# A change to a kernel

A Trainium2 kernel in Tile for eight cores. Each change is traced through the code before it is run; then its result is given, and at the end why.

## The inputs

From the reference program:

~~~python
D_MODEL = 1024
BATCH = 1
SEQ = 256
DEPTH = 2
N_MIXERS = 3
D_HEAD = 64
ROT_DIM = D_HEAD // 4
ROPE_THETA = 500000.0
D_FF = 2816
PLE_DIM = 256
RMS_EPS = 1e-6
NEG_INF = -1e30
N_NORMS = 8
A_PAIRS = ((128, 1), (512, 4), (2048, 16))
A_HEADS = 8
A_BLOCK = 64
B_HEADS = 16
B_KV_HEADS = 4
B_RADIUS = 128
B_BLOCK = 128
C_HEADS = 16
GRID_W = 64
NA_ROWS = 8
NA_COLS = 16
NA_QC = 16
NA_KC = 2 * NA_QC
kernel_name = "hybrid_dilated_swa_natten_macaron"
_drawn_inputs = setup_float32
def setup_float32(seed: int = 0) -> dict:
    key = jax.random.key(0)
    ks = jax.random.split(key, 16)
    f32 = jnp.float32
    def dense(k, shape, fan_in):
        return jax.random.normal(k, shape, f32) * (fan_in ** -0.5)
    n_a = len(range(0, DEPTH, N_MIXERS))
    n_b = len(range(1, DEPTH, N_MIXERS))
    n_c = len(range(2, DEPTH, N_MIXERS))
    ng = len(A_PAIRS)
    return {
        "x": jax.random.normal(ks[0], (BATCH, SEQ, D_MODEL), f32),
        "p": jax.random.normal(ks[1], (DEPTH, BATCH, SEQ, PLE_DIM), f32),
        "norm_g": 1.0 + 0.02 * jax.random.normal(ks[2], (DEPTH, N_NORMS, D_MODEL), f32),
        "ffn_wi": dense(ks[3], (DEPTH, 2, D_MODEL, 2 * D_FF), D_MODEL),
        "ffn_wo": dense(ks[4], (DEPTH, 2, D_FF, D_MODEL), D_FF),
        "ple_proj": dense(ks[5], (DEPTH, PLE_DIM, D_MODEL), PLE_DIM),
        "ple_gate": dense(ks[6], (DEPTH, D_MODEL, D_MODEL), D_MODEL),
        "a_wqkv": dense(ks[7], (n_a, D_MODEL, 3 * ng * A_HEADS * D_HEAD), D_MODEL),
        "a_wo": dense(ks[8], (n_a, A_HEADS * D_HEAD, D_MODEL), A_HEADS * D_HEAD),
        "b_wqkv": dense(ks[9], (n_b, D_MODEL, (B_HEADS + 2 * B_KV_HEADS) * D_HEAD), D_MODEL),
        "b_wo": dense(ks[10], (n_b, B_HEADS * D_HEAD, D_MODEL), B_HEADS * D_HEAD),
        "b_sink": 0.5 * jax.random.normal(ks[11], (n_b, B_HEADS), f32),
        "c_wqkv": dense(ks[12], (n_c, D_MODEL, 3 * C_HEADS * D_HEAD), D_MODEL),
        "c_wo": dense(ks[13], (n_c, C_HEADS * D_HEAD, D_MODEL), C_HEADS * D_HEAD),
        "c_rpb": 0.1 * jax.random.normal(ks[14], (n_c, C_HEADS, 2 * NA_ROWS - 1, 2 * NA_COLS - 1), f32),
    }
def setup_float32(seed=0):
    import zlib
    import numpy as np
    out = dict(_drawn_inputs(seed))
    spreads = {}
    factors = {'b_sink': 8.0}
    for name, (base, spread) in spreads.items():
        noise = np.random.default_rng([zlib.crc32(name.encode()), seed]).standard_normal(out[name].shape)
        drawn = base * np.exp(spread * noise) if base else spread * noise
        out[name] = __import__('jax').numpy.asarray(drawn.astype(out[name].dtype))
    for name, factor in factors.items():
        out[name] = (out[name] * factor).astype(out[name].dtype)
    return out
def setup_inputs():
    return {k: jnp.asarray(v).astype(jnp.bfloat16) for k, v in setup_float32(0).items()}
~~~

## The kernel

This version passes the check below. Lines that stand in the diff are not repeated here, as marked.

~~~python
import numpy as np
import concourse.bass as bass
from concourse import mybir
BF = mybir.dt.bfloat16
F32 = mybir.dt.float32
ACT = mybir.ActivationFunctionType
ALU = mybir.AluOpType
AX = mybir.AxisListType
D = 1024
FFC = 352
EPS = 1e-6
NEG = -1e30
FT = ((0, 128), (128, 128), (256, 96))
def input_shard_spec():
    return {}
def _positions():
    t = np.zeros((2, 128), np.int64)
    for h in range(2):
        for r in range(8):
            for i in range(16):
                t[h, r * 16 + i] = 16 * i + 2 * r + h
    return t
def _consts():
    import ml_dtypes
    pos = _positions()
    inv = 500000.0 ** (-np.arange(0, 16, 2, dtype=np.float32) / 16)
    rope = np.zeros((128, 2, 2, 16), np.float32)
    for h in range(2):
        ang = pos[h].astype(np.float32)[:, None] * inv[None, :].astype(np.float32)
        c, s = np.cos(ang), np.sin(ang)
        rope[:, h, 0, 0:8] = c
        rope[:, h, 0, 8:16] = c
        rope[:, h, 1, 0:8] = -s
        rope[:, h, 1, 8:16] = s
    ma = np.zeros((128, 2, 512), np.float32)
    mb = np.zeros((128, 2, 512), np.float32)
    for h in range(2):
        q = pos[h][:, None]
        for kt in range(2):
            k = pos[kt][None, :]
            ma[:, h, kt * 128:(kt + 1) * 128] = np.where(np.abs(q - k) <= 64, 0, NEG)
            vb = np.where(np.abs(q - k) <= 128, 0, NEG)
            mb[:, h, kt * 128:(kt + 1) * 128] = vb
            mb[:, h, 256 + kt * 128:256 + (kt + 1) * 128] = vb
        k = pos[h][None, :]
        ma[:, h, 256:384] = np.where((q % 4) == (k % 4), 0, NEG)
        ma[:, h, 384:512] = np.where((q % 16) == (k % 16), 0, NEG)
    cst = np.concatenate(
        [np.eye(128, dtype=np.float32), ma.reshape(128, -1), mb.reshape(128, -1)], axis=1
    ).astype(ml_dtypes.bfloat16)
    return cst, rope.reshape(128, 64)
def kernel(tc, ins, outs):
    nc = tc.nc
    out = outs[0]
    cst_np, rope_np = _consts()
    cst_d = nc.inline_tensor(cst_np, name="cstb")
    rope_d = nc.inline_tensor(rope_np, name="ropef")
    pid = nc.sync.partition_id()
    off = pid * 2
    ET = mybir.EngineType
    with (
        tc.sbuf_pool(name="w", bufs=1) as wp,
        tc.sbuf_pool(name="a", bufs=1) as ap,
        tc.sbuf_pool(name="s", bufs=3) as sp,
        tc.psum_pool(name="p", bufs=8) as pp,
    ):
        gate_on = [None]
        def ld(t, src):
            i = nc.sync.dma_start(out=t, in_=src)
            if gate_on[0] is not None:
                tc.add_manual_dep(i.ins, gate_on[0].ins.name,
                                  mybir.DependencyInfo(mybir.DependencyClass.Sync, mybir.DependencyReason.DATA),
                                  reason="spread the weight loads")
            return i
# ... lines 75 to 81 stand in the diff
        ones = wp.tile([128, 128], BF, name="ones")
# ... lines 83 to 102 stand in the diff
            wo[l][f] = wp.tile([128, 3, D], BF, name=f"wo{l}{f}", tag=f"wo{j}")
            for j, (o, n) in enumerate(FT):
                ld(wo[l][f][0:n, j, :], ins["ffn_wo"][l, f, bass.ds(pid * FFC + o, n), :])
        load_wi(0, 0)
        for h in range(2):
            ld(xo[h][:], xr[bass.ds(off + h, 1)].rearrange("o i d -> (o i) d"))
        load_wo(0, 0)
        ld(rope[:].rearrange("p a b c -> p (a b c)"), rope_d[:, :])
        aqkv = wp.tile([128, 8, 576], BF, name="aqkv", tag="aqkv")
        aw = ins["a_wqkv"][0].rearrange("(k p) (j c) -> p k j c", p=128, c=512)
        awo = wp.tile([128, 4, D], BF, name="awo", tag="awo")
        bw_ = {}
        po = [[ap.tile([16, 256], BF, name=f"po{l}{h}") for h in range(2)] for l in range(2)]
        pr = ins["p"].rearrange("l o (i r) c -> l r (o i) c", i=16)
        snk = ap.tile([128, 2], BF, name="snk")
        pg = [None, None]
        pj = [None, None]
        def load_aqkv(j0, j1):
            for j in range(j0, j1):
                ld(aqkv[:, :, j * 64:(j + 1) * 64], aw[:, :, j, bass.ds(pid * 64, 64)])
# ... lines 123 to 130 stand in the diff
            pj[l] = wp.tile([128, 2, D], BF, name=f"pj{l}", tag="pj")
            ld(pj[l][:], ins["ple_proj"][l].rearrange("(k p) d -> p k d", p=128))
        def load_pg(l, q):
            if q == 0:
                pg[l] = wp.tile([128, 8, D], BF, name=f"pg{l}", tag="pg")
            src = ins["ple_gate"][l].rearrange("(k p) d -> p k d", p=128)
            ld(pg[l][:, q * 4:q * 4 + 4, :], src[:, q * 4:q * 4 + 4, :])
        def load_bqkv():
            bqkv = wp.tile([128, 8, 256], BF, name="bqkv", tag="aqkv")
            bw = ins["b_wqkv"][0].rearrange("(k p) c -> p k c", p=128)
            ld(bqkv[:, :, 0:128], bw[:, :, bass.ds(pid * 128, 128)])
            ld(bqkv[:, :, 128:192], bw[:, :, bass.ds((pid // 2) * 64 + 1024, 64)])
            ld(bqkv[:, :, 192:256], bw[:, :, bass.ds((pid // 2) * 64 + 1280, 64)])
            bw_["qkv"] = bqkv
        def load_bwo(q):
# ... lines 146 to 165 stand in the diff
            fs = LOADS.pop(key, None)
            if fs:
                gate_on[0] = inst
# ... lines 169 to 174 stand in the diff
        gT = ap.tile([128, 8, 16], F32, name="gT")
# ... lines 176 to 182 stand in the diff
        ao_t = {(k, h): ap.tile([128, 8, 16], BF, name=f"ao{k}{h}") for k in range(2) for h in range(2)}
        shared = [t[:] for t in (*ag_t.values(), *aa_t.values(), *ao_t.values())]
        def setup_g():
            gps = ps(BF)
            for d in range(8):
                nc.tensor.transpose(gps[:, d * 16:(d + 1) * 16], gn[:, d * 128:(d + 1) * 128], ident[0:16, 0:16])
            nc.vector.tensor_copy(gT[:].rearrange("p a b -> p (a b)"), gps[:, 0:128])
            for j in (1, 5, 9, 13):
                nc.vector.tensor_scalar(gT[:, :, j], gT[:, :, j], 0.5, None, ALU.mult)
        def setup_x(h):
            sq = sp.tile([128, D], BF, name="sqx", tag="snd")
            ss = sp.tile([128, 1], F32, name="ssx")
            nc.scalar.activation(sq[:], xt[h][:], ACT.Square, accum_out=ss[:])
            nc.scalar.activation(ss[:], ss[:], ACT.Ln, scale=1.0 / D, bias=EPS)
            nc.scalar.activation(ss[:], ss[:], ACT.Exp, scale=-0.5)
            xn = sp.tile([128, D], BF, name="xn", tag="snd")
            nc.vector.tensor_scalar(xn[:], xt[h][:], ss[:], None, ALU.mult)
            return xn
        def setup_hn(h, xn):
            p2 = ps(BF)
# ... lines 203 to 213 stand in the diff
                nc.tensor.transpose(p_[:, d * 16:(d + 1) * 16], xo[h][:, d * 128:(d + 1) * 128], ident[0:16, 0:16])
            nc.vector.tensor_copy(hT[h][:].rearrange("p a b -> p (a b)"), p_[:, 0:128])
        def rstd(sq):
            p_ = ps()
            for d in range(8):
                nc.tensor.matmul(p_[:, 0:16], ones[:], sq[:, d, :], start=(d == 0), stop=(d == 7))
            r = sp.tile([128, 16], F32, name="rstd")
            nc.scalar.activation(r[:], p_[:, 0:16], ACT.Ln, bias=EPS)
            nc.scalar.activation(r[:], r[:], ACT.Exp, scale=-0.5)
            return r[:].unsqueeze(1).to_broadcast([128, 8, 16])
        def square(src):
            sq = sp.tile([128, 8, 16], BF, name="sq")
            nc.scalar.activation(sq[:], src, ACT.Square)
            return sq
        def gain(y, g):
            yg = sp.tile([128, 8, 16], F32, name="yg")
            nc.vector.tensor_tensor(yg[:], y, g, ALU.mult)
            return yg
        def sigmoid_den(u):
            nc.vector.tensor_scalar(u, u, 1e19, 1.0, ALU.min, ALU.add)
            nc.scalar.activation(u, u, ACT.Ln)
            nc.scalar.activation(u, u, ACT.Exp, scale=-1.0)
        kA = ap.tile([128, 2, 128], BF, name="kA")
        kB = ap.tile([128, 2, 128], BF, name="kB")
        vA = [ap.tile([128, 3, 2, 64], BF, name=f"vA{h}") for h in range(2)]
        vB = [ap.tile([128, 64], BF, name=f"vB{h}") for h in range(2)]
        sk = ap.tile([128, 2], F32, name="sk")
        nsk = ap.tile([128, 2], F32, name="nsk")
        with tc.collective(replica_groups=[list(range(8))], shared_outs=shared, sems=NS) as cc:
            sems = list(cc.sems)
            def allgather(dst, src):
                s = sems.pop(0)
                inc = cc.remote_dma_broadcast_einops(
                    dst[:].rearrange("p r d i -> p r (d i)"), src[:].rearrange("p d i -> p (d i)"),
                    remote_sem=s, repeat="R p f -> S p R f")
                cc.wait_inc(s, inc, acquire=[dst[:]])
            def alltoall(dst, src):
                s = sems.pop(0)
                inc = cc.remote_dma_broadcast_einops(dst, src, remote_sem=s, rearrange="R p S f -> S p R f")
# ... lines 253 to 296 stand in the diff
                alltoall(rcv[:].rearrange("p r d i -> p r (d i)"), snd[:].rearrange("p r d i -> p r (d i)"))
# ... lines 298 to 305 stand in the diff
                yg = gain(y, G(l, n))
                yield
                r = rstd(sq)
                nc.vector.tensor_tensor(yg[:], yg[:], r, ALU.mult)
                nc.vector.tensor_tensor(hT[h][:], hT[h][:], yg[:], ALU.add)
                if l == 1 and n == 7:
                    return
                sq = square(hT[h][:])
                n2 = (l * 8 + n + 1)
                hg = gain(hT[h][:], G(n2 // 8, n2 % 8))
                yield
                r = rstd(sq)
                hn = sp.tile([128, 8, 16], BF, name="hn")
                nc.vector.tensor_tensor(hn[:], hg[:], r, ALU.mult)
                res.append(hn)
            def rope_units(h, src, dst, n):
                cb = rope[:, h, 0, :].unsqueeze(1).to_broadcast([128, n, 16])
                sb = rope[:, h, 1, :].unsqueeze(1).to_broadcast([128, n, 16])
                t1 = sp.tile([128, 6, 16], F32, name="t1")
                t2 = sp.tile([128, 6, 16], F32, name="t2")
                nc.scalar.activation(dst[:, :, 16:64], src[:, :, 16:64], ACT.Copy)
                nc.vector.tensor_tensor(t1[:, 0:n, :], src[:, :, 0:16], cb, ALU.mult)
                nc.vector.tensor_tensor(t2[:, 0:n, 0:8], src[:, :, 8:16], sb[:, :, 0:8], ALU.mult)
                nc.vector.tensor_tensor(t2[:, 0:n, 8:16], src[:, :, 0:8], sb[:, :, 8:16], ALU.mult)
                nc.vector.tensor_tensor(dst[:, :, 0:16], t1[:, 0:n, :], t2[:, 0:n, :], ALU.add)
            def regroup(hn):
                t = sp.tile([128, 8, 128], BF, name="hr", tag="hr", bufs=2)
                for q in range(2):
                    nc.vector.tensor_copy(t[:, q * 4:q * 4 + 4, :].rearrange("p d (r i) -> p d r i", r=8),
                                          hn[:, :, q * 4:q * 4 + 4, :].rearrange("p r d i -> p d r i"))
                return t
            def softmax(s, nh, sink, P, di):
                w = 512 // nh
                nm = sp.tile([128, 2], F32, name="nm")
                den = sp.tile([128, 2], F32, name="den")
                nc.vector.tensor_reduce(nm[:, 0:nh], s[:].rearrange("p (g k) -> p g k", g=nh), AX.X, ALU.max, negate=True)
                if sink:
                    nc.vector.tensor_tensor(nm[:], nm[:], nsk[:], ALU.min)
                for g in range(nh):
                    nc.scalar.activation(P[:, g * w:(g + 1) * w], s[:, g * w:(g + 1) * w], ACT.Exp,
                                         bias=nm[:, g:g + 1], accum_out=den[:, g:g + 1])
                if sink:
                    es = sp.tile([128, 2], F32, name="es")
                    nc.vector.tensor_tensor(es[:], nm[:], sk[:], ALU.add)
                    nc.scalar.activation(es[:], es[:], ACT.Exp)
                    nc.vector.tensor_tensor(den[:], den[:], es[:], ALU.add)
                nc.vector.reciprocal(den[:, 0:nh], den[:, 0:nh])
                for g in range(nh):
                    nc.vector.tensor_scalar(di[:, g, :], ident, den[:, g:g + 1], None, ALU.mult)
            def transpose_p(P, di, nh):
                tp = ps()
                for k in range(4):
                    nc.tensor.matmul(tp[:, k * 128:(k + 1) * 128], P[:, k * 128:(k + 1) * 128], di[:, k * nh // 4, :], start=True, stop=True)
                PT = sp.tile([128, 4, 128], BF, name="PT")
                pf = PT[:].rearrange("p a b -> p (a b)")
                nc.vector.tensor_copy(pf[:, 0:256], tp[:, 0:256])
                nc.scalar.activation(pf[:, 256:512], tp[:, 256:512], ACT.Copy)
                return PT
            def mixer_a(h, hnr):
                hn = regroup(hnr)
                pq, pv = ps(), ps()
                for d in range(8):
                    mm = nc.tensor.matmul(pq[:, 0:384], hn[:, d, :], aqkv[:, d, 0:384], start=(d == 0), stop=(d == 7))
                    if d == 0:
                        gate(("m1", 0, h), mm)
                for d in range(8):
                    nc.tensor.matmul(pv[:, 0:192], hn[:, d, :], aqkv[:, d, 384:576], start=(d == 0), stop=(d == 7))
                qk = sp.tile([128, 6, 64], BF, name="qk")
                rope_units(h, pq[:, 0:384].rearrange("p (u c) -> p u c", u=6), qk[:], 6)
                pvv = pv[:, 0:192].rearrange("p (a b) -> p a b", a=3)
                nc.vector.tensor_copy(vA[h][:], pvv.unsqueeze(2).to_broadcast([128, 3, 2, 64]))
                yield
                tp = ps(BF)
                qf = qk[:].rearrange("p a b -> p (a b)")
                nc.tensor.transpose(tp[:, 0:128], qf[:, 0:128], ident)
                nc.tensor.transpose(tp[:, 128:256], qf[:, 192:320], ident)
                nc.tensor.transpose(tp[0:64, 256:384], qf[:, 128:192], ident)
                nc.tensor.transpose(tp[0:64, 384:512], qf[:, 320:384], ident)
                nc.scalar.activation(kA[:, h, :], tp[:, 128:256], ACT.Copy)
                nc.vector.tensor_scalar(qpad[h][0:64, 0, :], tp[0:64, 0:128], 0.125, None, ALU.mult)
                nc.vector.tensor_scalar(qpad[h][64:128, 1, :], tp[64:128, 0:128], 0.125, None, ALU.mult)
                nc.vector.tensor_scalar(qpad[h][0:64, 2, :], tp[0:64, 256:384], 0.125, None, ALU.mult)
# ... lines 388 to 394 stand in the diff
                P = sp.tile([128, 512], BF, name="P")
                di = sp.tile([128, 2, 128], BF, name="di")
                softmax(s, 1, False, P, di)
                yield
                PT = transpose_p(P, di, 1)
                yield
                o = ps()
                vs = (vA[0][:, 0], vA[1][:, 0], vA[h][:, 1], vA[h][:, 2])
                for k in range(4):
                    mm = nc.tensor.matmul(o[:, 0:128], vs[k].rearrange("p a b -> p (a b)"), PT[:, k, :], start=(k == 0), stop=(k == 3))
                gate(("v", 0, h), mm)
                so = sp.tile([128, 128], BF, name="so")
                nc.vector.tensor_copy(so[:], o[:, 0:128])
                rc = ao_t[0, h]
                alltoall(rc[:], so[:].rearrange("p (s i) -> p s i", s=8))
                yield
                oc = sp.tile([128, 4, 16], BF, name="oc")
# ... lines 412 to 424 stand in the diff
                hn = regroup(hnr)
                pq = ps()
                for d in range(8):
                    mm = nc.tensor.matmul(pq[:, 0:256], hn[:, d, :], bqkv[:, d, :], start=(d == 0), stop=(d == 7))
                    if d == 0:
                        gate(("m1", 1, h), mm)
                qk = sp.tile([128, 4, 64], BF, name="qkb")
                rope_units(h, pq[:, 0:192].rearrange("p (u c) -> p u c", u=3), qk[:, 0:3, :], 3)
                nc.vector.tensor_copy(qk[:, 3, :], qk[:, 2, :])
                nc.vector.tensor_copy(vB[h][:], pq[:, 192:256])
                yield
                tp = ps(BF)
                qf = qk[:].rearrange("p a b -> p (a b)")
                nc.tensor.transpose(tp[:, 0:128], qf[:, 0:128], ident)
                nc.tensor.transpose(tp[:, 128:256], qf[:, 128:256], ident)
                nc.scalar.activation(kB[:, h, :], tp[:, 128:256], ACT.Copy)
                nc.vector.tensor_scalar(qpad[h][0:64, 0, :], tp[0:64, 0:128], 0.125, None, ALU.mult)
# ... lines 442 to 448 stand in the diff
                P = sp.tile([128, 512], BF, name="P")
                di = sp.tile([128, 2, 128], BF, name="di")
                softmax(s, 2, True, P, di)
                yield
                PT = transpose_p(P, di, 2)
                yield
                o = ps()
                for j in range(2):
                    for k in range(2):
                        mm = nc.tensor.matmul(o[j * 64:(j + 1) * 64, 0:128], vB[k][:], PT[:, j * 2 + k, :], start=(k == 0), stop=(k == 1))
                gate(("v", 1, h), mm)
                so = sp.tile([128, 128], BF, name="so")
                nc.vector.tensor_copy(so[:], o[:, 0:128])
# ... lines 462 to 468 stand in the diff
                for k in range(2):
                    nc.tensor.transpose(tp[:, k * 16:(k + 1) * 16], po[l][h][:, k * 128:(k + 1) * 128], ident[0:16, 0:16])
                pT = sp.tile([128, 2, 16], BF, name="pT")
                nc.vector.tensor_copy(pT[:].rearrange("p a b -> p (a b)"), tp[:, 0:32])
                e = ps()
                for d in range(8):
                    for k in range(2):
                        nc.tensor.matmul(e[:, d * 16:(d + 1) * 16], pj[l][:, k, d * 128:(d + 1) * 128], pT[:, k, :], start=(k == 0), stop=(k == 1))
                eT[l, h] = ap.tile([128, 8, 16], F32, name=f"eT{l}{h}")
                nc.vector.tensor_copy(eT[l, h][:].rearrange("p a b -> p (a b)"), e[:, 0:128])
            def ple(h, l, hn):
                z = ps()
                for d in range(8):
                    for k in range(8):
                        mm = nc.tensor.matmul(z[:, d * 16:(d + 1) * 16], pg[l][:, k, d * 128:(d + 1) * 128], hn[:, k, :], start=(k == 0), stop=(k == 7))
                        if d == 0 and k == 0:
                            gate(("q", l, h), mm)
                u = sp.tile([128, 8, 16], F32, name="uz")
                uf = u[:].rearrange("p a b -> p (a b)")
                nc.scalar.activation(uf, z[:, 0:128], ACT.Exp, scale=-1.0)
                sigmoid_den(uf)
                nc.vector.tensor_tensor(u[:], u[:], eT[l, h][:], ALU.mult)
# ... lines 491 to 500 stand in the diff
                    ak += 1
                    yield
                    y = yield from (mixer_a if l == 0 else mixer_b)(h, cur)
                    yield from norms(h, y, l, 3, res)
                    cur = ag_t[ak, h]
# ... lines 506 to 512 stand in the diff
                    yield from norms(h, y, l, 7, res)
                    if l == 0:
                        cur = ag_t[ak, h]
                        allgather(cur, res.pop())
                        ak += 1
                    yield
                hb = sp.tile([128, 8, 16], BF, name="hn")
                nc.vector.tensor_copy(hb[:], hT[h][:])
                allgather(ag_t[ak, h], hb)
                yield
                hr = regroup(ag_t[ak, h])
                p_ = ps(BF)
                for d in range(8):
                    nc.tensor.transpose(p_[:, d * 128:(d + 1) * 128], hr[:, d, :], ident)
                ob = ap.tile([128, D], BF, name=f"ob{h}", tag=f"xt{h}")
                nc.vector.tensor_copy(ob[:, 0:512], p_[:, 0:512])
                nc.scalar.activation(ob[:, 512:1024], p_[:, 512:1024], ACT.Copy)
                nc.sync.dma_start(out=o5[h, 0:4], in_=ob[0:64, :])
                nc.scalar.dma_start(out=o5[h, 4:8], in_=ob[64:128, :])
                yield
            o5 = out[0].rearrange("(i r h) d -> h r i d", i=16, r=8, h=2)
            gens = {"a": half(0), "b": half(1)}
            def run(names):
                for t in names.split():
                    who = t[0]
                    if t[1:] == "ee0" or t[1:] == "ee1":
                        ple_e(int(t[-1]), "ab".index(who))
                        continue
                    next(gens[who])
            FFN = "af0 af1 af2 ag0 ag1 bf0 bf1 as bf2 an1 bg0 an2 bg1"
            MIX = "am1 am2 bs bn1 bn2 bm1 bm2 ac bc ap bp av bv ao bo an1 bn1 an2 bn2"
            with tc.manual_schedule(engines={ET.PE, ET.Activation, ET.DVE, ET.Pool}):
                setup_g()
                xn = [setup_x(h) for h in range(2)]
                for h in range(2):
                    setup_hn(h, xn[h])
                for h in range(2):
                    setup_h(h)
                run(FFN)
                nc.vector.tensor_copy(sk[:], snk[:])
                nc.vector.tensor_scalar(nsk[:], snk[:], -1.0, None, ALU.mult)
                run(MIX)
                run("aee0 bee0")
                run(FFN)
                run("aq bs an1 bn1 an2 bn2 bq")
                run("af0 af1 bn1 af2 bn2 ag0 ag1 bf0 bf1 as bf2 an1 bg0 an2 bg1")
                run(MIX)
                run("aee1 bee1")
                run(FFN)
                run("aq bs an1 bn1 bn2 bq az bn1 bz")
                run("ax bx")
~~~

## The check

Each version is built for the chip and then run in the instruction-level simulator with its race detector on. The run must end, and the outputs must be finite and agree with the reference within bounds. A version can fail by a data race, a semaphore race, a deadlock, NaN or inf, wrong values, a read of memory that it has not written, or a refusal by the build. The simulator fills memory that was never written with NaN and refuses most reads of bytes that still belong to an earlier tile. Tile gives a tile its slot at its first write; tiles of one tag take their slots in the order in which the code first writes them, while other ready work may be reordered; a deadlock over slots is found when the kernel is built.

## Change 1, to the kernel above

~~~diff
--- before.py
+++ after.py
@@ -75,7 +75,6 @@
         def ps(dtype=F32):
             n = 512 if dtype == F32 else 1024
             return pp.tile([128, n], dtype, name="ps", tag="ps")
-        nc.scalar.preload_act_table_set("natural_log_exp_and_others")
         cst = wp.tile([128, 128 + 2048], BF, name="cst")
         ident = cst[:, 0:128]
         rope = wp.tile([128, 2, 2, 16], F32, name="rope")
@@ -83,20 +82,22 @@
         nc.vector.memset(ones[:], 1.0 / D)
         xt = [ap.tile([128, D], BF, name=f"xt{h}") for h in range(2)]
         x4 = ins["x"][0].rearrange("(i r h) d -> h r i d", i=16, r=8, h=2)
-        for h in range(2):
-            nc.scalar.dma_start(out=xt[h][:], in_=x4[h])
-        nc.scalar.dma_start(out=cst[:, 0:128], in_=cst_d[:, 0:128])
         gn = ap.tile([16, D], BF, name="gn")
-        nc.scalar.dma_start(out=gn[:], in_=ins["norm_g"].rearrange("l n d -> (l n) d"))
+        nc.scalar.dma_start(out=xt[0][:], in_=x4[0])
+        nc.sync.dma_start(out=cst[:, 0:128], in_=cst_d[:, 0:128])
+        nc.sync.dma_start(out=gn[:], in_=ins["norm_g"].rearrange("l n d -> (l n) d"))
+        nc.scalar.dma_start(out=xt[1][:], in_=x4[1])
+        nc.scalar.preload_act_table_set("natural_log_exp_and_others")
         xo = [ap.tile([16, D], BF, name=f"xo{h}") for h in range(2)]
         xr = ins["x"][0].rearrange("(i r) d -> r i d", i=16)
         wi = [[None, None], [None, None]]
         wo = [[None, None], [None, None]]
-        def load_wi(l, f):
+        def load_wi(l, f, gs=(0, 1)):
             j = (2 * l + f) % 3
-            wi[l][f] = wp.tile([128, 8, 2 * FFC], BF, name=f"wi{l}{f}", tag=f"wi{j}")
+            if 0 in gs:
+                wi[l][f] = wp.tile([128, 8, 2 * FFC], BF, name=f"wi{l}{f}", tag=f"wi{j}")
             src = ins["ffn_wi"][l, f].rearrange("(k p) (g c) -> p k g c", p=128, g=2)
-            for g in range(2):
+            for g in gs:
                 ld(wi[l][f][:, :, g * FFC:(g + 1) * FFC], src[:, :, g, bass.ds(pid * FFC, FFC)])
         def load_wo(l, f):
             j = (2 * l + f) % 3
@@ -123,8 +124,8 @@
         def load_misc():
             ld(cst[:, 128:], cst_d[:, 128:])
             ld(snk[:], ins["b_sink"][:, bass.ds(pid * 2, 2)].partition_broadcast(128).rearrange("p o c -> p (o c)"))
-        def load_awo():
-            ld(awo[:], ins["a_wo"][0].rearrange("(r p) d -> p r d", p=128))
+        def load_awo(q):
+            ld(awo[:, 2 * q:2 * q + 2, :], ins["a_wo"][0].rearrange("(r p) d -> p r d", p=128)[:, 2 * q:2 * q + 2, :])
         def load_po(l):
             for h in range(2):
                 ld(po[l][h][:], pr[l, bass.ds(off + h, 1)].rearrange("o i d -> (o i) d"))
@@ -146,20 +147,30 @@
             if q == 0:
                 bw_["wo"] = wp.tile([128, 8, D], BF, name="bwo", tag="awo")
             ld(bw_["wo"][:, q * 4:q * 4 + 4, :], ins["b_wo"][0].rearrange("(r p) d -> p r d", p=128)[:, q * 4:q * 4 + 4, :])
+        load_aqkv(0, 5)
         LOADS = {
-            ("f0", 0, 0, 0): [lambda: load_aqkv(0, 9)],
-            ("f0", 0, 0, 1): [load_misc, load_awo],
-            ("m1", 0, 0): [lambda: load_wi(0, 1)],
-            ("m1", 0, 1): [lambda: load_wo(0, 1), lambda: load_po(0)],
-            ("v", 0, 0): [lambda: load_pg(0, 0)],
-            ("f0", 0, 1, 0): [lambda: load_pg(0, 1)],
-            ("f2", 0, 1, 0): [lambda: load_wi(1, 0)],
-            ("f0", 0, 1, 1): [lambda: load_wo(1, 0)],
-            ("q", 0, 1): [load_bqkv],
-            ("f0", 1, 0, 0): [lambda: load_bwo(0)],
-            ("f0", 1, 0, 1): [lambda: load_bwo(1), lambda: load_wi(1, 1)],
-            ("m1", 1, 0): [lambda: load_wo(1, 1), lambda: load_po(1)],
-            ("v", 1, 0): [lambda: load_pg(1, 0)],
+            ("f0", 0, 0, 0): [lambda: load_aqkv(5, 7)],
+            ("f0", 0, 0, 1): [lambda: load_aqkv(7, 9)],
+            ("s", 0, 0, 0): [load_misc],
+            ("s", 0, 0, 1): [lambda: load_awo(0)],
+            ("m1", 0, 0): [lambda: load_awo(1)],
+            ("m1", 0, 1): [lambda: load_wi(0, 1, (0,))],
+            ("c", 0, 0): [lambda: load_wi(0, 1, (1,))],
+            ("o", 0, 0): [lambda: load_wo(0, 1)],
+            ("o", 0, 1): [lambda: load_po(0)],
+            ("f0", 0, 1, 0): [lambda: load_pg(0, 0)],
+            ("f0", 0, 1, 1): [lambda: load_pg(0, 1)],
+            ("s", 0, 1, 0): [lambda: load_wi(1, 0, (0,))],
+            ("s", 0, 1, 1): [lambda: load_wi(1, 0, (1,))],
+            ("q", 0, 0): [lambda: load_wo(1, 0)],
+            ("f0", 1, 0, 0): [load_bqkv],
+            ("f0", 1, 0, 1): [lambda: load_bwo(0)],
+            ("s", 1, 0, 0): [lambda: load_bwo(1)],
+            ("s", 1, 0, 1): [lambda: load_wi(1, 1, (1,))],
+            ("m1", 1, 0): [lambda: load_wi(1, 1, (0,))],
+            ("m1", 1, 1): [lambda: load_wo(1, 1)],
+            ("c", 1, 0): [lambda: load_po(1)],
+            ("o", 1, 0): [lambda: load_pg(1, 0)],
             ("f0", 1, 1, 0): [lambda: load_pg(1, 1)],
         }
         def gate(key, inst):
@@ -169,6 +180,8 @@
                 for f in fs:
                     f()
                 gate_on[0] = None
+        def nodep(a, b):
+            tc.declare_no_dep(a.ins, b.ins, reason="disjoint parts of one tile")
         qpad = [ap.tile([128, 4, 128], BF, name=f"qpad{h}") for h in range(2)]
         for h in range(2):
             nc.gpsimd.memset(qpad[h][:], 0.0)
@@ -176,7 +189,7 @@
         def G(l, n, w=16):
             return gT[:, :, l * 8 + n].unsqueeze(2).to_broadcast([128, 8, w])
         hT = [ap.tile([128, 8, 16], F32, name=f"hT{h}") for h in range(2)]
-        hn0 = [ap.tile([128, 8, 8, 16], BF, name=f"hn0{h}") for h in range(2)]
+        hn0 = [ap.tile([128, 8, 128], BF, name=f"hn0{h}") for h in range(2)]
         NS = 2 * (5 + 1 + 6)
         ag_t = {(k, h): ap.tile([128, 8, 8, 16], BF, name=f"ag{k}{h}") for k in range(6) for h in range(2)}
         aa_t = {(k, h): ap.tile([128, 8, 8, 16], BF, name=f"aa{k}{h}") for k in range(4) for h in range(2)}
@@ -203,11 +216,11 @@
             for d in range(8):
                 nc.tensor.transpose(p2[:, d * 128:(d + 1) * 128], xn[:, d * 128:(d + 1) * 128], ident)
             for d in range(8):
-                src = p2[:, d * 128:(d + 1) * 128].rearrange("p (r i) -> p r i", r=8)
+                src = p2[:, d * 128:(d + 1) * 128]
                 if d % 2:
-                    nc.vector.tensor_scalar(hn0[h][:, :, d, :], src, gT[:, d, 0:1], None, ALU.mult)
+                    nc.vector.tensor_scalar(hn0[h][:, d, :], src, gT[:, d, 0:1], None, ALU.mult)
                 else:
-                    nc.scalar.activation(hn0[h][:, :, d, :], src, ACT.Copy, scale=gT[:, d, 0:1])
+                    nc.scalar.activation(hn0[h][:, d, :], src, ACT.Copy, scale=gT[:, d, 0:1])
         def setup_h(h):
             p_ = ps(BF)
             for d in range(8):
@@ -253,44 +266,65 @@
                 cc.wait_inc(s, inc, acquire=[dst])
             def ffn(h, l, f, hn, k):
                 w1, w2 = wi[l][f], wo[l][f]
-                hd = []
-                for j, (o, n) in enumerate(FT):
+                ug = sp.tile([128, 3, 128], F32, name="ug")
+                gs = sp.tile([128, 3, 128], F32, name="gs")
+                hd = sp.tile([128, 3, 128], BF, name="hd")
+                bank = {}
+                def ff1(g, js):
                     p_ = ps()
-                    pv = p_[:, 0:256].rearrange("p (g t) -> p g t", g=2)
-                    for g in range(2):
+                    for j in js:
+                        o, n = FT[j]
+                        pv = p_[0:n, (j % 2) * 128:(j % 2) * 128 + 128].rearrange("p (r i) -> p r i", r=8)
                         for d in range(8):
-                            mm = nc.tensor.matmul(
-                                pv[0:n, g, :].rearrange("p (r i) -> p r i", r=8),
-                                w1[:, d, g * FFC + o:g * FFC + o + n], hn[:, :, d, :],
-                                start=(d == 0), stop=(d == 7))
-                            if g == 0 and d == 0:
-                                gate((f"f{j}", l, f, h), mm)
-                    u = sp.tile([128, 128], F32, name="u")
-                    nc.scalar.activation(u[0:n], pv[0:n, 0, :], ACT.Exp, scale=-1.0)
-                    gs = sp.tile([128, 128], F32, name="gs")
-                    sigmoid_den(u[0:n])
-                    nc.vector.tensor_tensor(gs[0:n], u[0:n], pv[0:n, 0, :], ALU.mult)
-                    t = sp.tile([128, 128], BF, name="hd", tag=f"hd{j}")
-                    nc.vector.tensor_tensor(t[0:n], gs[0:n], pv[0:n, 1, :], ALU.mult)
-                    hd.append(t)
-                    yield
+                            mm = nc.tensor.matmul(pv, w1[:, d, g * FFC + o:g * FFC + o + n], hn[d], start=(d == 0), stop=(d == 7))
+                            if d == 0 and j == 0:
+                                gate((f"f{g}", l, f, h), mm)
+                    bank[g, js[0]] = p_[0:FT[js[0]][1], 0:128 * len(js)].rearrange("p (j t) -> p j t", t=128)
+                def sig(js):
+                    u = ug[0:FT[js[0]][1], js[0]:js[-1] + 1, :]
+                    nc.scalar.activation(u, bank[0, js[0]], ACT.Exp, scale=-1.0)
+                    sigmoid_den(u)
+                def glu(js, k):
+                    n, sl = FT[js[0]][1], slice(js[0], js[-1] + 1)
+                    if k == 0:
+                        nc.vector.tensor_tensor(gs[0:n, sl], ug[0:n, sl], bank[0, js[0]], ALU.mult)
+                    else:
+                        nc.vector.tensor_tensor(hd[0:n, sl], gs[0:n, sl], bank[1, js[0]], ALU.mult)
+                ff1(0, (0, 1))
+                sig((0, 1))
+                yield
+                ff1(0, (2,))
+                ff1(1, (0, 1))
+                sig((2,))
+                glu((0, 1), 0)
+                glu((0, 1), 1)
+                yield
+                ff1(1, (2,))
+                glu((2,), 0)
+                glu((2,), 1)
+                yield
                 w2 = wo[l][f]
                 snd = sp.tile([128, 8, 8, 16], BF, name="snd")
+                cps = []
                 for b in range(2):
                     p_ = ps()
                     pv = p_[:].rearrange("p (d t) -> p d t", d=4)
                     for dd in range(4):
                         d = b * 4 + dd
                         for j, (o, n) in enumerate(FT):
-                            nc.tensor.matmul(pv[:, dd, :], w2[0:n, j, d * 128:(d + 1) * 128], hd[j][0:n],
+                            nc.tensor.matmul(pv[:, dd, :], w2[0:n, j, d * 128:(d + 1) * 128], hd[0:n, j, :],
                                              start=(j == 0), stop=(j == 2))
                     for q in range(2):
                         dst = snd[:, :, b * 4 + q * 2:b * 4 + q * 2 + 2, :].rearrange("p s d i -> p d s i")
                         src = pv[:, q * 2:q * 2 + 2, :].rearrange("p d (s i) -> p d s i", s=8)
                         if q:
-                            nc.scalar.activation(dst, src, ACT.Copy)
+                            cp = nc.scalar.activation(dst, src, ACT.Copy)
                         else:
-                            nc.vector.tensor_copy(dst, src)
+                            cp = nc.vector.tensor_copy(dst, src)
+                        for cq, c in cps:
+                            if cq != q:
+                                nodep(cp, c)
+                        cps.append((q, cp))
                     if b == 0:
                         yield
                 rcv = aa_t[k, h]
@@ -298,8 +332,10 @@
                 yield
                 p_ = ps()
                 for r in range(8):
-                    nc.tensor.matmul(p_[:, 0:128], ident, rcv[:, r, :, :].rearrange("p d i -> p (d i)"),
-                                     start=(r == 0), stop=(r == 7))
+                    mm = nc.tensor.matmul(p_[:, 0:128], ident, rcv[:, r, :, :].rearrange("p d i -> p (d i)"),
+                                          start=(r == 0), stop=(r == 7))
+                    if r == 0:
+                        gate(("s", l, f, h), mm)
                 return p_[:, 0:128].rearrange("p (d i) -> p d i", d=8)
             def norms(h, y, l, n, res):
                 sq = square(y)
@@ -388,7 +424,8 @@
                 nc.scalar.activation(qpad[h][0:64, 3, :], tp[0:64, 384:512], ACT.Copy)
                 yield
                 s = ps()
-                nc.tensor.matmul(s[:], ident, cst[:, 128 + 512 * h:128 + 512 * (h + 1)], start=True, stop=False, skip_group_check=True)
+                mm = nc.tensor.matmul(s[:], ident, cst[:, 128 + 512 * h:128 + 512 * (h + 1)], start=True, stop=False, skip_group_check=True)
+                gate(("c", 0, h), mm)
                 nc.tensor.matmul(s[:, 256:384], qpad[h][:, 1, :], kA[:, h, :], start=False, stop=False, skip_group_check=True)
                 nc.tensor.matmul(s[:, 384:512], qpad[h][:, 2, :], qpad[h][:, 3, :], start=False, stop=False, skip_group_check=True)
                 nc.tensor.matmul(s[:, 0:256], qpad[h][:, 0, :], kA[:].rearrange("p a b -> p (a b)"), start=False, stop=True, skip_group_check=True)
@@ -412,13 +449,15 @@
                 rv = rc[:].rearrange("p (j e) i -> p j e i", e=2)
                 nc.vector.tensor_copy(oc[0:64], rv[0:64, :, 0, :])
                 nc.scalar.activation(oc[64:128], rv[64:128, :, 1, :], ACT.Copy)
-                return out_proj(oc, awo, 4)
-            def out_proj(rc, w, n):
+                return out_proj(h, oc, awo, 4)
+            def out_proj(h, rc, w, n):
                 y = ps()
                 yv = y[:, 0:128].rearrange("p (d i) -> p d i", d=8)
                 for d in range(8):
                     for r in range(n):
-                        nc.tensor.matmul(yv[:, d, :], w[:, r, d * 128:(d + 1) * 128], rc[:, r, :], start=(r == 0), stop=(r == n - 1))
+                        mm = nc.tensor.matmul(yv[:, d, :], w[:, r, d * 128:(d + 1) * 128], rc[:, r, :], start=(r == 0), stop=(r == n - 1))
+                        if d == 0 and r == 0:
+                            gate(("o", n // 8, h), mm)
                 return yv
             def mixer_b(h, hnr):
                 bqkv = bw_["qkv"]
@@ -442,7 +481,8 @@
                 nc.vector.tensor_scalar(qpad[h][64:128, 1, :], tp[64:128, 0:128], 0.125, None, ALU.mult)
                 yield
                 s = ps()
-                nc.tensor.matmul(s[:], ident, cst[:, 1152 + 512 * h:1152 + 512 * (h + 1)], start=True, stop=False, skip_group_check=True)
+                mm = nc.tensor.matmul(s[:], ident, cst[:, 1152 + 512 * h:1152 + 512 * (h + 1)], start=True, stop=False, skip_group_check=True)
+                gate(("c", 1, h), mm)
                 for j in range(2):
                     nc.tensor.matmul(s[:, j * 256:(j + 1) * 256], qpad[h][:, j, :],
                                      kB[:].rearrange("p a b -> p (a b)"), start=False, stop=(j == 1), skip_group_check=True)
@@ -462,7 +502,7 @@
                 rc = ao_t[1, h]
                 alltoall(rc[:], so[:].rearrange("p (s i) -> p s i", s=8))
                 yield
-                return out_proj(rc, bw_["wo"], 8)
+                return out_proj(h, rc, bw_["wo"], 8)
             eT = {}
             def ple_e(l, h):
                 tp = ps(BF)
@@ -491,10 +531,10 @@
                 return u[:]
             def half(h):
                 res = []
-                cur = hn0[h]
+                cur = [hn0[h][:, d, :].rearrange("p (r i) -> p r i", r=8) for d in range(8)]
                 ak = 0
                 for l in range(2):
-                    y = yield from ffn(h, l, 0, cur, l * 2)
+                    y = yield from ffn(h, l, 0, cur if l == 0 else [cur[:, :, d, :] for d in range(8)], l * 2)
                     yield from norms(h, y, l, 1, res)
                     cur = ag_t[ak, h]
                     allgather(cur, res.pop())
@@ -506,7 +546,7 @@
                     allgather(cur, res.pop())
                     ak += 1
                     yield
-                    y = yield from ffn(h, l, 1, cur, l * 2 + 1)
+                    y = yield from ffn(h, l, 1, [cur[:, :, d, :] for d in range(8)], l * 2 + 1)
                     yield from norms(h, y, l, 5, res)
                     yield
                     y = ple(h, l, res.pop())
~~~

### Trace

1. Hunks in order.
- The activation table preload moves behind two x loads, and the `cst` and `gn` loads move to the sync queue.
- `load_wi` takes `gs` and allocates only when 0 is in it. `load_awo(q)` is halved.
- `LOADS` is re-keyed with "s", "c" and "o". `load_aqkv(0, 5)` is ungated.
- `nodep` is new. `hn0` becomes `[128, 8, 128]`.
- `ffn` uses `ug`, `gs`, `hd` of three blocks and PSUM banks shared by blocks 0 and 1. The `snd` copies get `nodep`.
- Gates are added in the reduction, both score matmuls and `out_proj`. `half` passes lists of eight operands.

2. Does a load run on a `None` tile? `load_wi(1, 1, (1,))` sits under ("s",1,0,1), and its allocating partner `(0,)` sits under ("m1",1,0). In `MIX`, "am1 am2 bs" traces half a's first mixer matmul before half b's reduction. Tracing order is therefore `(0,)` then `(1,)`, and the tile exists.

3. Do the step names still match the yields? The new `ffn` yields three times, then once after `b == 0`, then once after `alltoall`. The old one did the same. "bs" is still the sixth `next`, so step 2 stands.

4. Other split loads:
- wi(0,1): part 0 is at bm1 and part 1 at ac, which is later.
- wi(1,0): "as" of the second FFN, then its "bs" in "aq bs".
- pg0: af0 then bf0. pg1: ao, then af0 of ffn(1,1).
- bwo: bf0 creates it, and the following "as" fills q=1.
- awo: am1 then bs; `awo` already exists and is read at ao.

Each tile is made before its second load.

5. Is every tile loaded before its reader is traced? `load_misc` is at the first "as", ahead of the `sk` copy and of ac. aqkv blocks 0-4 are ungated, 5-6 load at af0, 7-8 at bf0, all before am1. wo(0,1) is at ao, po(0) at bo before aee0, wo(1,0) at aq before ag0 of layer 1, bqkv at af0 before am1, wo(1,1) at bm1, and po(1) at ac before aee1. The early `w2 = wo[l][f]` is reassigned before use. All keys fire: `n // 8` gives 0 for n=4 and 1 for n=8, and `f0` fires at g=0, j=0.

6. Slots of reused weight tags. bqkv takes aqkv's slot after both mixer_a halves. bwo takes awo's after bo. wi(1,1) reuses wi0 and wo(1,1) reuses wo0, whose readers ended with ffn(0,0). pg1 is requested at ao of layer 1, after bq read pg0. pj1 comes after bee0. No new owner is requested before the old readers in traced order, so no cycle forms.

7. `ff1(0,(0,1))`: j=0 writes columns 0-127 and j=1 columns 128-255 of one bank, 128 rows each. The groups run one after the other. The second `start` clears bits for the bank, while the Trainium skill's PSUM page says the data stays; group 0 is already complete. For j=2, `(j % 2) * 128` is 0 and rows are 0-95, matching `p_[0:96, 0:128]`. The bank view and `ug[0:n, sl]` have equal shapes.

8. Unwritten rows? `hd[96:128, 2]` is never written, but the second product reads `hd[0:n, j, :]` with n=96. `ug` and `gs` follow the same bound. This closes.

9. PSUM pressure: one half holds at most three FFN banks, in its second step (blocks 0/1 of both gates, and block 2 of gate 0). After that step only block 2's first bank stays. The other half holds at most a few, below 8.

10. Operands of `hn[d]`: for layer 0 `hn0[:, d, :]` is split as (r i), 8 by 16. Later ones are `cur[:, :, d, :]`, also 8 by 16. `setup_hn` writes every d. The mixers still receive the tile `cur`. Legal and consistent.

11. Space in bytes per partition.
- Weight pool: 256+4352+256+33792+18432+9216+16384+4096+16384 = 103168.
- Pool "a": xt/ob 4096, gn 2048, xo 4096, po 2048, snk 32, qpad 2048, gT 512, hT 1024, hn0 4096, ag 24576, aa 16384, ao 1024, kA/kB 1024, vA 1536, vB 256, sk/nsk 64, eT 2048 = 66912.
- Pool "s": snd 6144, ssx 96, rstd 192, sq 768, yg 1536, hn 768, ug 4608, gs 4608, hd 2304, t1/t2 2304, hr 4096, nm/den/es 288, PT 3072, P 3072, di 1536, qk 2304, qkb 1536, so 768, oc 384, pT 192, uz 1536 = 42112.

The sum is 212192 against about 212,800 (about 208 KiB). It fits by about 600 bytes, a thin margin.

12. `nodep` on `snd`. DVE copies d 0-1, ACT 2-3, then DVE 4-5, ACT 6-7. The destinations interleave in address but share no byte. The sent data is complete, since `alltoall` reads the whole tile and no edge to it is declared away.

13. Do the same two copies meet elsewhere? For one b, both read bank `p_`: DVE columns 0-255, ACT 256-511. The Trainium skill's PSUM page says two engines reading one bank and quadrant together collide, even on disjoint columns. The declared pair includes `(b, q=0)` with `(b, q=1)`. Whether the declaration also lifts the bank ordering is not visible. Both accesses are reads, so no value depends on their order unless the collision itself is modelled.

14. Slot reuse of `snd`: ACT's first write no longer follows DVE's first write. It must itself wait for the last use of the old tile on its bytes. The declaration names only the two copies, and the release of the old tile is another edge. The printed lines remove nothing there.

15. The moved preload still precedes the first `Square` on the ACT queue. `ident` and `gn` arrive by sync DMAs whose readers are tracked through their tiles.

16. Weighing: tracing order, shapes, gates, slots and bytes close. The riskiest new access is the DVE/ACT pair reading one bank under `nodep`; a bank conflict is the leading alternative, then the thin space. The line nearest to closing it is `tc.declare_no_dep(a.ins, b.ins, reason="disjoint parts of one tile")`, over disjoint writes and read-only PSUM sources. The forecast is a pass with real doubt.

Verdict before the run: it passes the check (chance of passing: 62 in 100).

### Result

The version failed with a data race.

~~~text
concourse.bass_interp.WorkerRaceCondition: Worker process crashed during simulation: 1 (exit code 1), 2 (exit code 1), 3 (exit code 1), 4 (exit code 1), 5 (exit code 1), 6 (exit code 1), 7 (exit code 1), 8 (exit code 1)
Worker 1 raised bass_rust.PsumBankConflict: PSUM bank conflict (core 0): DVE READ(ps_342) and the earlier Activation READ(ps_342) both use PSUM bank 7, partitions 0-31, and nothing orders them: the earlier instruction is Activation instruction #23 and engine DVE is only synchronized with Activation instructions through #22. Two engines may not access one 2048-byte PSUM bank within the same 32-partition quadrant at the same time, reads included and whether or not their bytes overlap (here partitions 0-127 on Activation and 0-127 on DVE): the bank is one single-ported RAM per partition and the h [cut]
Prior Instruction I-356 : ACT Activation wait:S[PE_88]>=100 out=[dt.bfloat16@snd_341_set+32:[[1024, 128], [16, 2], [128, 8], [1, 16]]] in=[dt.float32@ps_342_set+256:[[512, 128], [1, 256]], 0, 1, 0] func=ActivationFunctionType.Copy  update:S[Activation_88]++1 layer=timed_kernel
Current Instruction I-355 : DVE TensorCopy wait:S[PE_88]>=100 out=[dt.bfloat16@snd_341_set:[[1024, 128], [16, 2], [128, 8], [1, 16]]] in=[dt.float32@ps_342_set:[[512, 128], [1, 256]]]  update:S[DVE_88]++1 layer=timed_kernel
Prior Instruction Traceback:
File "kernel.py", line 591, in kernel
run(FFN)
File "kernel.py", line 581, in run
next(gens[who])
File "kernel.py", line 537, in half
y = yield from ffn(
~~~

## Trying a fix

Step 13: `ps_342` in bank 7 is that `p_`. DVE's I-355 is ordered only through Activation #22, one short of I-356, #23, and `nodep(cp, c)` lifted the edge that made I-356 wait for I-355 (message cut afterwards). The repair keeps same-`b` edges and declares only cross-`b` pairs, which read different tiles.

~~~diff
--- before.py
+++ after.py
@@ -322,8 +322,8 @@
                         else:
                             cp = nc.vector.tensor_copy(dst, src)
-                        for cq, c in cps:
-                            if cq != q:
+                        for cb, cq, c in cps:
+                            if cb != b and cq != q:
                                 nodep(cp, c)
-                        cps.append((q, cp))
+                        cps.append((b, q, cp))
                     if b == 0:
                         yield
~~~

Within one `b`, DVE and Activation are again ordered on their shared bank. Across `b` the copies read separate `p_` tiles and write disjoint parts of `snd`; should the second take the first's slot, its matmuls wait for the first's readers. Tiles and space totals are unchanged. The early stop may have hidden another fault in the gated loads, but the build finished, so a pass is likely. Chance of passing: 83 in 100.

The patched version passed the check.

The run bears out the order kept within one `b`: the race is gone and the check ends in a pass, though the patched version was not run on a chip. The fault is cured; given up is the overlap of the DVE and ACT copies of one bank. Of the cross-`b` pairs, at most DVE's second copy is freed: ACT's still follows DVE's first through ACT's own queue. A separate `ps()` tile for each `q` would also keep the two engines off one bank; that version was not run.

## Why change 1 failed

The deciding rule is in the Trainium skill's PSUM page: no two engines on one bank and quadrant at once, reads of disjoint columns included. In the passing kernel the same split copies had no `nodep`, so Tile's same-bank ordering protected them. A chip would be harmed too: that page measures the error and mostly wrong data for such read pairs when they overlap.

The trace in hindsight. Step 13 found the exact pair and cited the rule, then dismissed it: "Both accesses are reads, so no value depends on their order unless the collision itself is modelled." The same PSUM page says colliding readers mostly get wrong data, and the result shows that the detector reports a bank conflict between reads.

Step 13 also left open whether the declaration lifts the bank order. The printed `tc.declare_no_dep(a.ins, b.ins, ...)` names two instructions and no buffer, so nothing in it limits it to `snd`.

Step 12 tested only the destination bytes and the send. Step 16 then called that declaration the line nearest to closing the risk, although it is the line that opens it. The `cps` list shows it: at `b` = 0, `q` = 1, the only entry is the DVE copy of the same `p_`, the pair that step 13 had already named. The patched version adds the missing test, `cb != b`.

The byte sum of step 11 recounts to 212192, and the yield count of step 3 also holds.

To carry over. When a no-dependency declaration is added between two instructions on different engines, compare every operand of the pair, sources as well as destinations. A shared PSUM bank and quadrant still needs an order, even for two reads of disjoint columns.
